# A change to a kernel

A Trainium2 kernel in Tile for eight cores. Each change is traced through the code before it is run; then its result is given, and at the end why.

## The inputs

From the reference program:

~~~python
D_MODEL = 1024
BATCH = 1
SEQ = 128
DEPTH = 2
DEC_BATCH = 1
DEC_SEQ = 512
PAST_LEN = 128
GRID_W = 64
CONV_W = 512
N_HEADS = 8
HEAD_DIM = 64
ATTN_W = N_HEADS * HEAD_DIM
POOL_W = 512
POOL_SIZES = (2, 4, 8, 16)
POOL_GROUP = POOL_W // len(POOL_SIZES)
N_BRANCH = 3
BRANCH_W = 512
WIN_H_MAX = 8
WIN_W = 16
Q_BLK_W = 16
K_BAND_W = Q_BLK_W + WIN_W
CTX_Q_BLOCK = 128
D_FF = 2816
CONV_K = 3
EPS = 1e-6
IN_W = 3 * CONV_W + 3 * ATTN_W + POOL_W + N_BRANCH * D_MODEL
kernel_name = "hybrid_diffusion_prefix_trunk_step"
F32 = jnp.float32
_drawn_inputs = setup_float32
def setup_float32(seed: int = 0) -> dict:
    key = jax.random.key(0)
    ks = jax.random.split(key, 24)
    nrm = jax.random.normal
    D = D_MODEL
    return {
        "x_prompt": nrm(ks[0], (BATCH, SEQ, D), F32),
        "x_sample": nrm(ks[1], (DEC_BATCH, DEC_SEQ, D), F32),
        "cache_kv": nrm(ks[2], (DEC_BATCH, DEPTH, 2, N_HEADS, PAST_LEN, HEAD_DIM), F32),
        "c": nrm(ks[3], (DEC_BATCH, D), F32),
        "c_ctx": nrm(ks[4], (D,), F32),
        "w_mod": nrm(ks[5], (DEPTH, D, 6 * D), F32) * (0.5 * D ** -0.5),
        "b_mod": nrm(ks[6], (DEPTH, 6 * D), F32) * 0.02,
        "g_norm1": 1.0 + 0.02 * nrm(ks[7], (DEPTH, D), F32),
        "g_norm2": 1.0 + 0.02 * nrm(ks[8], (DEPTH, D), F32),
        "w_in": nrm(ks[9], (DEPTH, D, IN_W), F32) * D ** -0.5,
        "conv_w": nrm(ks[10], (DEPTH, CONV_K, CONV_W), F32) * CONV_K ** -0.5,
        "rpb": nrm(ks[11], (DEPTH, N_HEADS, 2 * WIN_H_MAX - 1, 2 * WIN_W - 1), F32) * 0.1,
        "pool_w": nrm(ks[12], (DEPTH, len(POOL_SIZES), POOL_GROUP, POOL_GROUP), F32) * POOL_GROUP ** -0.5,
        "pool_scale": 1.0 + 0.02 * nrm(ks[13], (DEPTH, POOL_W), F32),
        "w_branch": nrm(ks[14], (DEPTH, N_BRANCH, BRANCH_W, D), F32) * BRANCH_W ** -0.5,
        "w_out": nrm(ks[15], (DEPTH, D, D), F32) * D ** -0.5,
        "ffn_w_up": nrm(ks[16], (DEPTH, D, 2 * D_FF), F32) * D ** -0.5,
        "ffn_conv": nrm(ks[17], (DEPTH, CONV_K, D_FF), F32) * CONV_K ** -0.5,
        "ffn_w_down": nrm(ks[18], (DEPTH, D_FF, D), F32) * D_FF ** -0.5,
        "g_final": 1.0 + 0.02 * nrm(ks[19], (D,), F32),
    }
def setup_float32(seed=0):
    import zlib
    import numpy as np
    out = dict(_drawn_inputs(seed))
    spreads = {}
    factors = {'cache_kv': 3.418,
     'g_norm1': 2.813,
     'g_norm2': 6.731,
     'rpb': 23.856,
     'pool_scale': 8.0,
     'g_final': 8.174}
    for name, (base, spread) in spreads.items():
        noise = np.random.default_rng([zlib.crc32(name.encode()), seed]).standard_normal(out[name].shape)
        drawn = base * np.exp(spread * noise) if base else spread * noise
        out[name] = __import__('jax').numpy.asarray(drawn.astype(out[name].dtype))
    for name, factor in factors.items():
        out[name] = (out[name] * factor).astype(out[name].dtype)
    return out
def setup_inputs():
    return {k: jnp.asarray(v).astype(jnp.bfloat16) for k, v in setup_float32(0).items()}
~~~

## The kernel

This version passes the check below. Parts that the changes do not touch are left out, as marked.

~~~python
import numpy as np
import ml_dtypes
import concourse.bass as bass
from concourse import mybir
ALL = ("core_a", "core_b", "hbm")
F32 = mybir.dt.float32
BF = mybir.dt.bfloat16
ACT = mybir.ActivationFunctionType
ALU = mybir.AluOpType
AX = mybir.AxisListType
G8 = [list(range(8))]
D = 1024
EPS = 1e-6
NEG = -1e30
def input_shard_spec():
    return {
        "cache_kv": (None, None, None, ALL, None, None),
        "c": (None, ALL),
        "c_ctx": (ALL,),
        "w_mod": (None, ALL, None),
        "g_norm2": (None, ALL),
        "g_final": (ALL,),
        "conv_w": (None, None, ALL),
        "rpb": (None, ALL, None, None),
        "w_branch": (None, None, None, ALL),
# ... lines 26 to 29 left out
def _pool_table():
    t = np.zeros((4, 128, 5, 144), np.float32)
    for g, w in enumerate((2, 4, 8, 16)):
        for N, tiles, base in ((512, 4, 0), (128, 1, 4)):
            for to in range(N):
                lo, hi = max(0, to - w // 2), min(N, to - w // 2 + w)
                for si in range(lo, hi):
                    i = si // 128
                    off = max(0, 128 * i - 8)
                    v = 1.0 / (hi - lo) - (1.0 if si == to else 0.0)
                    t[g, si - 128 * i, base + i, to - off] = v
    return t.astype(ml_dtypes.bfloat16)
def _mask_table():
    m = np.full((128, 3, 32), NEG, np.float32)
    for v, j in enumerate((0, 1, 3)):
        kb = min(max(j * 16 - 8, 0), 32)
        for q in range(128):
            qc = 16 * j + q % 16
            cs = min(max(qc - 8, 0), 48)
            for kk in range(32):
                if cs <= kb + kk < cs + 16:
                    m[q, v, kk] = 0.0
    return np.ascontiguousarray(m[::-1]).astype(ml_dtypes.bfloat16)
class Stream:
    pass
def kernel(tc, ins, outs):
    import contextlib
    nc = tc.nc
    V, A, T = nc.vector, nc.scalar, nc.tensor
    ET = mybir.EngineType
    pool_tab = nc.inline_tensor(_pool_table().reshape(4, 128, 720), name="pooltab")
    mask_tab = nc.inline_tensor(_mask_table().reshape(128, 96), name="masktab")
    ident_tab = nc.inline_tensor(np.eye(128, dtype=np.float32).astype(ml_dtypes.bfloat16), name="identtab")
    flip_tab = nc.inline_tensor(np.ascontiguousarray(np.eye(128, dtype=np.float32)[::-1]).astype(ml_dtypes.bfloat16), name="fliptab")
    rpb_pad = nc.dram_tensor("rpb_pad", [1024], BF)
    es = contextlib.ExitStack()
    with es:
        cp = es.enter_context(tc.sbuf_pool(name="const", bufs=1))
        wp = es.enter_context(tc.sbuf_pool(name="work", bufs=2))
        w1 = es.enter_context(tc.sbuf_pool(name="work1", bufs=1))
        xp = es.enter_context(tc.sbuf_pool(name="exch", bufs=1))
        pmm = es.enter_context(tc.psum_pool(name="pmm", bufs=5))
        pat = es.enter_context(tc.psum_pool(name="pat", bufs=3))
        es.enter_context(tc.manual_schedule(engines={ET.PE, ET.Activation, ET.DVE, ET.SP}))
        def psum_mm():
            return pmm.tile([128, 512], F32, name="mm")
        def psum_at():
            return pat.tile([128, 512], F32, name="at")
        def mm(out, lhsT, rhs, start, stop):
            return T.matmul(out, lhsT=lhsT, rhs=rhs, start=start, stop=stop, skip_group_check=True)
        AG = "R p f -> S p R f"
        sends = []
        def chain(i):
            if sends:
                tc.add_manual_dep(i, sends[-1].name, mybir.DependencyInfo(mybir.DependencyClass.NoSync, mybir.DependencyReason.DATA), reason="send order")
            sends.append(i)
        def exch(items, stream):
            with tc.collective(replica_groups=G8, shared_outs=[d for d, _, _ in items], sems=len(items), stream=stream) as cc:
                for k, (d, s, pat_) in enumerate(items):
                    sz = {"sizes": {"p": 16}} if "(p g)" in pat_ else {}
                    n = cc.remote_dma_broadcast_einops(d, s, remote_sem=cc.sems[k], repeat=pat_, **sz)
                    chain(nc.cur_bb.bb.instructions[-1])
                    cc.wait_inc(cc.sems[k], n, acquire=[d])
        flight = []
        def load(out, in_, depth=3, after=None):
            i = nc.sync.dma_start(out=out, in_=in_)
            dep = lambda o: tc.add_manual_dep(i.ins, o.ins.name, mybir.DependencyInfo(mybir.DependencyClass.Sync, mybir.DependencyReason.DATA), reason="pace")
            if len(flight) >= depth:
                dep(flight[-depth])
            if after is not None:
                dep(after)
            flight.append(i)
            return i
        cR = cp.tile([2, 128], BF, name="cR")
        A.dma_start(out=cR[0:1, :], in_=ins["c"][:, :])
        A.dma_start(out=cR[1:2, :], in_=ins["c_ctx"].rearrange("(o d) -> o d", o=1))
        ident = cp.tile([128, 128], BF, name="ident")
        A.dma_start(out=ident[:], in_=ident_tab[:, :])
        B2 = cp.tile([96, 128], BF, name="B2")
        A.dma_start(out=B2[:], in_=ins["b_mod"].rearrange("l (j d) -> (l j) d", d=128))
        R = cp.tile([64, 128], BF, name="R")
        V.memset(R[:], 0.0)
        A.dma_start(out=R[0:8, :], in_=ins["g_norm1"][0].rearrange("(k p) -> k p", p=128))
        wmod = [cp.tile([128, 48, 128], BF, name="wmod") for l in range(1)] * 2
        def load_wmod(l, q, **kw):
            return load(wmod[l][:, 8 * q:8 * q + 8, :].rearrange("p j d -> p (j d)"), ins["w_mod"][l][:, 1024 * q:1024 * q + 1024], **kw)
        for q in range(2):
            load_wmod(0, q, depth=4)
        S, P = Stream(), Stream()
        xn = xp.tile([128, 5, 1024], BF, name="xall", offset=0)
        for t in range(4):
            load(xn[:, t, :], ins["x_sample"][0, t * 128:(t + 1) * 128, :], depth=4)
        load(xn[:, 4, :], ins["x_prompt"][0], depth=4)
        pid = nc.sync.partition_id()
        flip = cp.tile([128, 128], BF, name="flip")
        rp1 = cp.tile([1, 1024], BF, name="rp1")
        V.memset(rp1[:], 0.0)
        nc.sync.dma_start(out=rp1[:, 32:32 + 930], in_=ins["rpb"].rearrange("l o r c -> o (l r c)"))
        def load_small():
            nc.sync.dma_start(out=R[9:11, :], in_=ins["g_norm2"][:, :])
            nc.sync.dma_start(out=R[11:12, :], in_=ins["g_final"].rearrange("(o d) -> o d", o=1))
            fc = ins["ffn_conv"].rearrange("l t d -> (l t) d")
            for m in range(3):
                w = 128 if m < 2 else 96
                nc.sync.dma_start(out=R[12 + 6 * m:18 + 6 * m, :w], in_=fc[:, m * 128:m * 128 + w])
            nc.sync.dma_start(out=R[30:38, :], in_=ins["pool_scale"].rearrange("l (g e) -> (l g) e", g=4))
            nc.sync.dma_start(out=R[38:44, :64], in_=ins["conv_w"].rearrange("l t d -> (l t) d"))
            nc.sync.dma_start(out=R[8:9, :], in_=ins["g_norm1"][1:2, bass.ds(pid * 128, 128)])
        G1F, G1O, G2O, GFO, FCV, PSC, CVW = 0, 8, 9, 11, 12, 30, 38
        for st, n, i, nm in ((S, 512, 0, "S"), (P, 128, 1, "P")):
            st.n, st.i, st.nm, st.nt = n, i, nm, n // 128
            st.h = cp.tile([128, 8, n], BF, name="h" + nm)
            st.u = [cp.tile([128, n + 2], BF, name="u%d" % m + nm) for m in range(3)]
            for t in st.u:
                nc.gpsimd.memset(t[:, 0:1], 0.0)
                nc.gpsimd.memset(t[:, n + 1:n + 2], 0.0)
            st.hm = cp.tile([64, n + 2], BF, name="hm" + nm)
            nc.gpsimd.memset(st.hm[:, 0:1], 0.0)
            nc.gpsimd.memset(st.hm[:, n + 1:n + 2], 0.0)
        wmf = wmod[0][:].rearrange("p j d -> p (j d)")
        xgs = [{k: wmf[:, o_:o_ + 8 * w_].rearrange("p (r f) -> p r f", r=8) for k, o_, w_ in (("A", 0, 256), ("B", 2048, 256), ("P", 4096, 128))},
               {k: cp.tile([128, 8, w_], BF, name="xg" + k)[:] for k, w_ in (("A", 258), ("B", 254), ("P", 128))}]
        ones = cp.tile([128, 128], BF, name="ones")
        V.memset(ones[:], 1.0)
        win, wbr, wout, wup, wdn, wp2, wb2, ckv, wbp, E, bmt = [], [], [], [], [], [], [], [], [], [], []
        for l in range(2):
            win.append(cp.tile([128, 8, 832], BF, name="win%d" % l))
            wbr.append(cp.tile([128, 2, 4, 128], BF, name="wbr%d" % l))
            wout.append(cp.tile([128, 8, 128], BF, name="wout%d" % l))
            wup.append(cp.tile([128, 8, 2, 352], BF, name="wup%d" % l))
            wdn.append(cp.tile([128, 8, 3, 128], BF, name="wdn%d" % l))
            wp2.append(wp2[0] if l else w1.tile([128, 4, 128], BF, name="wp2"))
            wb2.append(wb2[0] if l else w1.tile([128, 4, 128], BF, name="wb2"))
            ckv.append(cp.tile([128, 2, 64], BF, name="ckv%d" % l))
            wbp.append(cp.tile([128, 8, 128], BF, name="wbp%d" % l))
            E.append(cp.tile([128, 8, 48], BF, name="E%d" % l))
            bmt.append([cp.tile([128, 8, 32], BF, name="bm%d%d" % (l, v)) for v in range(3)])
        def load_win(l, secs, **kw):
            wi = ins["w_in"][l].rearrange("(k p) c -> p k c", p=128)
            for s in secs:
                if s < 7:
                    off = {0: 256, 3: 320, 1: 0, 4: 64, 2: 128, 5: 192, 6: 384}[s]
                    load(win[l][:, :, off:off + 64], wi[:, :, bass.ds(pid * 64 + s * 512, 64)], **kw)
                else:
                    b = s - 7
                    load(win[l][:, :, 448 + b * 128:576 + b * 128], wi[:, :, bass.ds(pid * 128 + 3584 + b * 1024, 128)], **kw)
                kw.pop("after", None)
        def load_ckv(l):
            load(ckv[l][:], ins["cache_kv"][0, l, :, 0, :, :].rearrange("v p d -> p v d"))
        def load_branch(l, **kw):
            wb = ins["w_branch"][l]
            load(wp2[l][:], ins["pool_w"][l].rearrange("g c e -> c g e"), **kw)
            load(wb2[l][:], wb[2].rearrange("(g e) c -> e g c", g=4))
            for b in range(2):
                load(wbr[l][:, b, :, :], wb[b].rearrange("(q g) c -> q g c", g=4))
        def load_out(l, **kw):
            load(wout[l][:], ins["w_out"][l].rearrange("(k p) c -> p k c", p=128), **kw)
        def load_up(l, **kw):
            wu = ins["ffn_w_up"][l].rearrange("(k p) (h c) -> p k h c", p=128, h=2)
            for kk in range(4):
                for h in range(2):
                    load(wup[l][:, 2 * kk:2 * kk + 2, h, :], wu[:, 2 * kk:2 * kk + 2, h, bass.ds(pid * 352, 352)], **kw)
                    kw.pop("after", None)
        def load_dn(l, **kw):
            wd = ins["ffn_w_down"][l].rearrange("(r q) c -> q r c", r=8)
            for m in range(3):
                w = 128 if m < 2 else 96
                load(wdn[l][:w, :, m, :], wd[m * 128:m * 128 + w, :, :], **kw)
                kw.pop("after", None)
        load_win(0, (1, 4, 2, 5, 0, 3), depth=4)
        nc.sync.dma_start(out=rpb_pad[:].rearrange("(o f) -> o f", o=1), in_=rp1[:])
        load_win(0, (6, 9), depth=4)
        mtab = cp.tile([128, 3, 32], BF, name="mtab")
        nc.sync.dma_start(out=mtab[:].rearrange("p a b -> p (a b)"), in_=mask_tab[:, :])
        def load_E(l):
            base = 32 + l * 465
            for r in range(8):
                src = bass.AP(rpb_pad, base + r * 31 - 16, [[1, 16], [31, 8], [1, 48]])
                nc.sync.dma_start(out=E[l][16 * r:16 * r + 16, :, :], in_=src)
        nc.sync.dma_start(out=flip[:], in_=flip_tab[:, :])
        load_E(0)
        btab = cp.tile([128, 5, 144], BF, name="btab")
        pidh = nc.sync.snap(pid // 2)
        load(btab[:].rearrange("p a b -> p (a b)"), pool_tab[bass.ds(pidh, 1), :, :].rearrange("o p f -> (o p) f"))
        load_ckv(0)
        load_win(0, (7,), depth=4)
        load_small()
        load_win(0, (8,), depth=4)
        for q in range(2, 6):
            load_wmod(0, q, depth=4)
        xo = win[1][:].rearrange("p k c -> p (k c)")[:, 0:640].rearrange("p (t d) -> p t d", t=5)
        load(xo[:, 0:4, :], ins["x_sample"][0, :, bass.ds(pid * 128, 128)].rearrange("(t p) d -> p t d", p=128))
        load(xo[:, 4, :], ins["x_prompt"][0, :, bass.ds(pid * 128, 128)])
        load_branch(0)
        load_out(0)
        pc = psum_at()
        pcb = pc[:].bitcast(BF)
        T.transpose(pcb[:, 0:2], cR[:, :], ident[0:2, 0:2])
        cf = cp.tile([128, 2], F32, name="cf")
        V.tensor_copy(cf[:], pcb[:, 0:2])
        cth = cp.tile([128, 2], F32, name="cth")
        A.activation(cth[:], cf[:], ACT.Tanh, scale=0.5)
        V.tensor_scalar(cth[:], cth[:], 1.0, 0.5, ALU.add, ALU.mult)
        cT = cp.tile([128, 2], BF, name="cT")
        V.tensor_tensor(cT[:], cth[:], cf[:], ALU.mult)
        C = cp.tile([128, 64], F32, name="C")
        bT = cp.tile([128, 96], F32, name="bT")
        msum, mod, av, gtv, shb, mg8 = [], [], [], [], [], []
        for l in range(2):
            msum.append(cp.tile([128, 6, 8, 2], F32, name="msum%d" % l))
            mod.append(cp.tile([128, 6, 2], F32, name="mod%d" % l))
            av.append(cp.tile([128, 2, 2], F32, name="av%d" % l))
            gtv.append(cp.tile([128, 2], F32, name="gtv%d" % l))
            shb.append(cp.tile([128, 2, 8, 2], BF, name="shb%d" % l))
            mg8.append(mg8[0] if l else [cp.tile([128, 8, 32], F32, name="mg8a"), cp.tile([128, 8, 64], F32, name="mg8b")])
        pidv = nc.vector.partition_id()
        def mods_send(l, q):
            ps = psum_at()
            lo, hi = (0, 16) if q == 0 else (16, 48)
            for jk in range(lo, hi):
                mm(ps[:, 2 * (jk - lo):2 * (jk - lo) + 2], wmod[l][:, jk, :], cT[:], True, True)
            w = 2 * (hi - lo)
            mp = w1.tile([128, w], F32, name="mp%d" % q)
            V.tensor_copy(mp[:], ps[:, 0:w])
            exch([(mg8[l][q][:], mp[:], AG)], "M")
        def mods_recv(l, q):
            lo, hi = (0, 16) if q == 0 else (16, 48)
            ms = msum[l][:].rearrange("p j k s -> p (j k s)")[:, 2 * lo:2 * hi]
            V.tensor_reduce(ms, mg8[l][q][:].rearrange("p r c -> p c r"), axis=AX.X, op=ALU.add)
            mj = msum[l][:].rearrange("p j k s -> p (j k) s")[:, lo:hi, :]
            V.tensor_tensor(mj, mj, bT[:, 48 * l + lo:48 * l + hi].unsqueeze(2).broadcast_to([128, hi - lo, 2]), ALU.add)
        def mods_own(l):
            V.tensor_copy(mod[l][:].unsqueeze(2), msum[l][:, :, bass.ds(pidv, 1), :])
            for i in range(2):
                g = C[:, G1O:G1O + 1] if i == 0 else C[:, G2O + l:G2O + l + 1]
                if (l, i) != (0, 0):
                    V.tensor_scalar(av[l][:, i, :], mod[l][:, 1 + 3 * i, :], 1.0, g, ALU.add, ALU.mult)
                    V.tensor_copy(shb[l][:, i, :, :], msum[l][:, 3 * i, :, :])
            V.tensor_scalar(gtv[l][:], mod[l][:, 2, :], 0.5, None, ALU.mult)
        bias = [[cp.tile([128, 6, 2], F32, name="bias%d%d" % (l, i)) for i in range(2)] for l in range(2)]
        hb = [cp.tile([128, 3, 2], F32, name="hb%d" % l) for l in range(2)]
        nc.gpsimd.memset(bias[0][0][:], 0.0)
        nc.gpsimd.memset(hb[0][:], 0.0)
        def make_bias(l, i):
            ps = psum_at()
# ... lines 275 to 288 left out
            else:
                pv = ps[:, 0:12].rearrange("p (h t s) -> p h t s", h=2, t=3)
                bv = b[:].rearrange("p (h t) s -> p h t s", h=2)
                V.tensor_copy(bv[:, :, 0:2, :], pv[:, :, 0:2, :])
                V.tensor_copy(bv[:96, :, 2, :], pv[:96, :, 2, :])
        def make_pool_w(l, between):
            pt_ = psum_at()
            ptb_ = pt_[:].bitcast(BF)
            for g in range(4):
                T.transpose(ptb_[:, g * 128:(g + 1) * 128], wp2[l][:, g, :], ident[:])
            pwT = w1.tile([128, 8, 2, 64], BF, name="pwT")
            for g in range(4):
                V.tensor_scalar(pwT[:, 2 * g:2 * g + 2, :, :],
                                ptb_[:, g * 128:(g + 1) * 128].rearrange("p (r c) -> p r c", r=2).unsqueeze(2).broadcast_to([128, 2, 2, 64]),
                                C[:, PSC + 4 * l + g:PSC + 1 + 4 * l + g], None, ALU.mult)
            between()
            for hf in range(2):
                ps = psum_at()
                for rr in range(4):
                    r = hf * 4 + rr
                    mm(ps[:, rr * 128:(rr + 1) * 128], pwT[:, r, :, :].rearrange("p a c -> p (a c)"), wb2[l][:, r // 2, :], True, True)
                A.copy(wbp[l][:, hf * 4:hf * 4 + 4, :].rearrange("p r c -> p (r c)"), ps[:])
        def make_biasmask(l):
            for v, o in enumerate((16, 8, 0)):
                nc.gpsimd.tensor_tensor(bmt[l][v][:], E[l][:, :, o:o + 32], mtab[:, v, :].unsqueeze(1).broadcast_to([128, 8, 32]), ALU.add)
        I32 = mybir.dt.int32
        def newton_rsqrt(src, nb, scale):
            m = wp.tile([128, 5], F32, name="nm")[:, :nb]
            y = wp.tile([128, 5], F32, name="ny")[:, :nb]
            h = wp.tile([128, 5], F32, name="nh")[:, :nb]
            t = wp.tile([128, 5], F32, name="nt")[:, :nb]
            V.tensor_scalar(m, src, scale, EPS, ALU.mult, ALU.add)
            V.tensor_scalar(y.bitcast(I32), m.bitcast(I32), -0.5, float(0x5F3759DF), ALU.mult, ALU.add)
            V.tensor_scalar(h, m, -0.5, None, ALU.mult)
# ... lines 323 to 327 left out
        sqb = {k: cp.tile([128, w_], BF, name="sq" + k) for k, w_ in (("A", 384), ("B", 256), ("P", 128))}
        sss = [{k: cp.tile([128, 8, 3], F32, name="ss%s%d" % (k, q)) for k in "ABP"} for q in range(2)]
        for k in "AB":
            nc.gpsimd.memset(sqb[k][:], 0.0)
        NB = {"A": 3, "B": 2, "P": 1}
        def norm_x(st, key, lo, hi, a):
            n = hi - lo
            x = st.x[:, lo:hi]
            A.activation(sqb[key][:, :n], x, ACT.Square)
            xa = w1.tile([128, 258], BF, name="xa" + key)
            V.tensor_scalar(xa[:, :n], x, a, None, ALU.mult)
            return xa
        def norm_send(q_, key, n, xa):
            nb = (n + 127) // 128
            ps = psum_at()
            for q in range(nb):
                mm(ps[:, q:q + 1], sqb[key][:, 128 * q:128 * q + 128], ones[:, 0:1], True, True)
            row = w1.tile([128, 3], F32, name="row" + key)
            V.tensor_copy(row[:, :nb], ps[:, 0:nb])
            exch([(sss[q_][key][:, :, 0:nb], row[:, 0:nb], AG), (xgs[q_][key][:, :, :n], xa[:, :n], AG)], key)
        def norm_stats(q_, key, n):
            nb = (n + 127) // 128
            tot = wp.tile([128, 3], F32, name="ntot")
            V.tensor_reduce(tot[:, :nb], sss[q_][key][:, :, 0:nb].rearrange("p r q -> p q r"), axis=AX.X, op=ALU.add)
            y = newton_rsqrt(tot[:, :nb], nb, 1.0 / D)
            dgs = w1.tile([128, NB[key], 128], BF, name="dgs" + key)
            for q in range(nb):
                w = min(128, n - 128 * q)
                V.tensor_scalar(dgs[:, q, :w], ident[:, :w], y[:, q:q + 1], None, ALU.mult)
            return dgs
        def norm_apply(q_, st, key, lo, hi, dgs):
            n = hi - lo
            pr_ = psum_at()
            for q in range((n + 127) // 128):
                w = min(128, n - 128 * q)
                mm(pr_[:, 128 * q:128 * q + w], ones[:], dgs[:, q, :w], True, True)
            rst = w1.tile([128, 258], BF, name="rst" + key)
            A.copy(rst[:, :n], pr_[:, :n])
            for k0, k1 in ((0, 2), (2, 8)):
                V.tensor_tensor(st.h[:, k0:k1, lo:hi], xgs[q_][key][:, k0:k1, :n], rst[:, :n].unsqueeze(1).broadcast_to([128, k1 - k0, n]), ALU.mult)
        def gemm(ps, lhs, rhs, ks=8):
            for k in range(ks):
                r = mm(ps, lhs(k), rhs(k), k == 0, k == ks - 1)
            return r
        def sm_head(ps, ncols):
            nmx = wp.tile([128, 1], F32, name="nmx")
            V.tensor_reduce(nmx[:], ps[:, :ncols], axis=AX.X, op=ALU.max, negate=True)
            pr = wp.tile([128, 384], BF, name="pr")
            sm = wp.tile([128, 1], F32, name="smx")
            A.activation(pr[:, :ncols], ps[:, :ncols], ACT.Exp, bias=nmx[:], accum_out=sm[:])
            return pr, sm
        def sm_norm(sm):
            rc = wp.tile([128, 1], F32, name="rc")
            V.reciprocal(rc[:], sm[:])
            dg = wp.tile([128, 128], BF, name="dg")
            V.tensor_scalar(dg[:], ident[:], rc[:], None, ALU.mult)
            return dg
        def sm_tr(pr, dg, ncols):
            pp = psum_at()
            for t in range(ncols // 128):
                mm(pp[:, t * 128:(t + 1) * 128], pr[:, t * 128:(t + 1) * 128], dg[:], True, True)
            pT = wp.tile([128, 384], BF, name="pT")
            A.copy(pT[:, :ncols], pp[:, :ncols])
            return pT
        def win_sec(st, l, ps, s, lo, hi, p0=0):
            return gemm(ps[:, p0 + lo:p0 + hi], lambda k: win[l][:, k, s * 128:s * 128 + 128], lambda k: st.h[:, k, lo:hi])
        def region(st, nm, shape, off):
            return xp.tile(shape, BF, name=nm, offset=off)
        def conv_y(st, l, pbq, q0):
            n, i, nm = st.n, st.i, st.nm
            b = bias[l][0]
            cw = lambda t: C[0:64, CVW + 3 * l + t:CVW + 1 + 3 * l + t]
            cy = w1.tile([64, n], BF, name="cy" + nm)
            cv = w1.tile([64, n], BF, name="cv" + nm)
            return [lambda: V.tensor_scalar(cy[:], st.hm[:, 0:n], cw(0), None, ALU.mult),
                    lambda: V.scalar_tensor_tensor(cy[:], st.hm[:, 1:n + 1], cw(1), cy[:], ALU.mult, ALU.add),
                    lambda: V.scalar_tensor_tensor(cy[:], st.hm[:, 2:n + 2], cw(2), cy[:], ALU.mult, ALU.add),
                    lambda: V.scalar_tensor_tensor(cv[:], pbq[0:64, q0:q0 + n], b[0:64, 2, i:i + 1], cy[:], ALU.add, ALU.mult)], cv
        def pool_pz(st, l, ps, c0):
            for t in range(st.nt):
                for k in range(8):
                    mm(ps[:, c0 + t * 64:c0 + (t + 1) * 64], st.h[:, k, t * 128:(t + 1) * 128], win[l][:, k, 384:448], k == 0, k == 7)
        def pool_band(st, pzs):
            n = st.n
            pd = psum_mm()
            tb = 0 if st.i == 0 else 4
            for t in range(st.nt):
                lo, hi = max(0, 128 * t - 8), min(n, 128 * t + 136)
                mm(pd[0:64, lo:hi], pzs[:, t, :], btab[:, tb + t, 0:hi - lo], t == 0, t == st.nt - 1)
            pl = w1.tile([128, n // 2], BF, name="pl" + st.nm)
            for hf in range(2):
                A.copy(pl[64 * hf:64 * hf + 64, :], pd[0:64, hf * (n // 2):(hf + 1) * (n // 2)])
            return pl
        def pool_proj(st, l, plg, outs_):
            for r in range(8):
                for hf in range(2):
                    mm(outs_[hf], wbp[l][64 * hf:64 * hf + 64, r, :], plg[64 * hf:64 * hf + 64, r, :], r == 0, r == 7)
        HALF = "R (p g) f -> S (R p) g f"
        def gates(st, l, b_):
            n, i, nm = st.n, st.i, st.nm
            pg = psum_mm()
            g = w1.tile([128, n], BF, name="g%d" % b_ + nm)
            st.g[b_] = g
            def piece(ks, lo=0, hi=n):
                for k in ks:
                    mm(pg[:, lo:hi], win[l][:, k, 448 + b_ * 128:576 + b_ * 128], st.h[:, k, lo:hi], k == 0, k == 7)
            def fin():
                A.activation(g[:], pg[:, :n], ACT.Tanh, bias=hb[l][:, b_, i:i + 1], scale=0.5)
            return piece, fin
        def mixer(l, norm_b, norm_p, hooks):
            run = lambda k: hooks.get(k, lambda: None)()
            b = bias[l][0]
            S.g, P.g = [None] * 3, [None] * 3
            pck, pbq, phv = psum_mm(), psum_mm(), psum_mm()
            cb = 256
            win_sec(S, l, pck, 0, 0, cb)
            if l == 0:
                norm_b[0]()
            win_sec(S, l, pbq, 2, 0, cb)
            win_sec(S, l, phv, 1, 0, cb)
            if l == 0:
                norm_b[1]()
            else:
                norm_b()
            ga, fa = gates(S, l, 2)
            if l == 1:
                ga(range(8), 0, cb)
                run("sec")
            r = win_sec(S, l, pck, 0, cb, 512)
            ck = w1.tile([128, 512], BF, name="ckS")
            A.activation(ck[:], pck[:], ACT.Identity, bias=b[:, 0, 0:1])
            if l == 0:
                norm_p()
            win_sec(S, l, pbq, 2, cb, 512)
            qT = w1.tile([128, 512], BF, name="qTS")
            V.tensor_scalar(qT[64:128, :].rearrange("p (j r q) -> p r j q", j=4, r=8),
                            pbq[64:128, :].rearrange("p (r j q) -> p r j q", r=8, j=4), b[64:128, 2, 0:1], 0.125, ALU.add, ALU.mult)
            ptv = psum_at()
            pvb = ptv[:].bitcast(BF)
            T.transpose(pvb[0:64, 512:640], ckv[l][:, 0, :], ident[:])
            ktc = w1.tile([128, 128], BF, name="ktc")
            V.tensor_copy(ktc[64:128, :], pvb[0:64, 512:640])
            win_sec(S, l, phv, 1, cb, 512)
            vb = w1.tile([128, 4, 8, 32], BF, name="vb")
            pa_ = phv[64:128, :]
            for j0 in range(2):
                o_ = vb[64:128, j0::2, :, :]
                i_ = bass.AP(pa_.tensor, pa_.offset + 8 * j0, [list(pa_.ap[0]), [24, 2], [64, 8], [1, 32]])
                A.activation(o_, i_, ACT.Identity, bias=b[64:128, 1, 0:1])
            def score(j):
                kb = min(max(16 * j - 8, 0), 32)
                v = (0, 1, 1, 2)[j]
                sc = psum_at()
                mm(sc[:, 0:256], flip[:], bmt[l][v][:].rearrange("p a b -> p (a b)"), True, False)
                ql = qT[64:128, 128 * j:128 * j + 128]
                kr = ck[64:128, :].rearrange("p (r c) -> p r c", c=64)[:, :, kb:kb + 32]
                mm(sc[:, 0:256], ql, kr, False, False)
                mm(sc[:, 256:384], ql, ktc[64:128, :], False, True)
                return sc
            po = [None, None]
            vn = w1.tile([128, 8, 64], BF, name="vnS")
            def pv(j, pT):
                for t in range(3):
                    vt = vn[:, 2 * j + t, :] if t < 2 else ckv[l][:, 1, :]
                    pv.last = mm(po[j // 2][64:128, (j % 2) * 128:(j % 2) * 128 + 128], vt, pT[:, t * 128:(t + 1) * 128], t == 0, t == 2)
            at = w1.tile([64, 512], BF, name="atS")
            def at_out(q):
                V.tensor_copy(at[:, q * 256:(q + 1) * 256].rearrange("p (r j q) -> p r j q", r=8, j=2),
                              po[q][64:128, 0:256].rearrange("p (j r q) -> p r j q", j=2, r=8))
                exch([(S.atg[q][:], at[:, q * 256:(q + 1) * 256], HALF)], "AB"[q])
            plg = region(S, "plgS", [128, 8, 256], 0)
            S.atg = [region(S, "atg%dS" % q, [128, 4, 256], 4096 + 2048 * q) for q in range(2)]
            cvg = region(S, "cvgS", [128, 4, 512], 8192)
            h0 = sm_head(score(0), 384)
            h1 = sm_head(score(1), 384)
            V.scalar_tensor_tensor(S.hm[:, 1:513], phv[0:64, :], b[0:64, 1, 0:1], ck[0:64, :], ALU.add, ALU.mult)
# ... lines 504 to 506 left out
            pzs = w1.tile([128, 4, 64], BF, name="pzsS")
# ... lines 508 to 517 left out
            pl = pool_band(S, pzs)
            exch([(plg[:], pl[:], AG)], "C")
            d1 = sm_norm(h1[1])
            if l == 0:
                ga(range(0, 4))
            else:
                ga(range(0, 8), cb, 512)
                norm_p()
            po[0] = psum_mm()
            pv(0, T0)
            T1 = sm_tr(h1[0], d1, 384)
            cops, cv = conv_y(S, l, pbq, 0)
            cops[0]()
            h3 = sm_head(score(3), 384)
            d2 = sm_norm(h2[1])
            if l == 0:
                ga(range(4, 8))
            pv(1, T1)
            at_out(0)
            fa()
            T2 = sm_tr(h2[0], d2, 384)
            cops[1]()
            gb, fb = gates(S, l, 0)
            gb(range(0, 4))
            run("mod0")
            d3 = sm_norm(h3[1])
            po[1] = psum_mm()
            pv(2, T2)
            T3 = sm_tr(h3[0], d3, 384)
            cops[2]()
            gb(range(4, 8))
            fb()
            pv(3, T3)
            cops[3]()
            exch([(cvg[:], cv[:], HALF)], "C")
            at_out(1)
            load_up(l, depth=2, after=pv.last)
            load_dn(l, depth=2)
            gc, fc_ = gates(S, l, 1)
            make_pool_w(l, lambda: gc(range(0, 8)))
            fc_()
            run("own")
            p2 = [psum_mm(), psum_mm()]
            pool_proj(S, l, plg, [p[:, :256] for p in p2])
            t2 = w1.tile([128, 512], BF, name="gt2S")
            for hf in range(2):
                V.scalar_tensor_tensor(t2[:, 256 * hf:256 * hf + 256], S.g[2][:, 256 * hf:256 * hf + 256], 1.0, p2[hf][:, :256], ALU.add, ALU.mult)
            p0 = psum_mm()
            for a in range(4):
                mm(p0[:], wbr[l][:, 0, a, :], cvg[:, a, :], a == 0, a == 3)
            t0 = w1.tile([128, 512], BF, name="gt0S")
            V.scalar_tensor_tensor(t0[:], S.g[0][:], 1.0, p0[:], ALU.add, ALU.mult)
            m1 = w1.tile([128, 512], BF, name="m1S")
            V.tensor_tensor(m1[:], t2[:], t0[:], ALU.add)
            p1 = psum_mm()
            for q in range(2):
                for a in range(4):
                    mm(p1[:].rearrange("p (r c) -> p r c", r=8)[:, :, 32 * q:32 * q + 32], wbr[l][:, 1, a, :],
                       S.atg[q][:, a, :].rearrange("p (r c) -> p r c", r=8), a == 0, a == 3)
            t1 = w1.tile([128, 512], BF, name="gt1S")
            m2 = w1.tile([128, 512], BF, name="m2S")
            mgs = []
            for q, s_ in enumerate((slice(0, 258), slice(258, 512))):
                w_ = s_.stop - s_.start
                V.scalar_tensor_tensor(t1[:, s_], S.g[1][:, s_], 1.0, p1[:, s_], ALU.add, ALU.mult)
                V.tensor_tensor(m2[:, s_], m1[:, s_], t1[:, s_], ALU.add)
                mg = region(S, "mg%dS" % q, [128, 8, w_], 12288 + 4128 * q)
                exch([(mg[:], m2[:, s_], AG)], "AB"[q])
                mgs.append(mg)
            pp_ = psum_mm()
            for s in range(3):
                win_sec(P, l, pp_, s, 0, 128, 128 * s)
            pool_pz(P, l, pp_, 384)
            ckP = w1.tile([128, 128], BF, name="ckP")
            A.activation(ckP[:], pp_[:, 0:128], ACT.Identity, bias=b[:, 0, 1:2])
            pzsP = w1.tile([128, 1, 64], BF, name="pzsP")
            A.copy(pzsP[:].rearrange("p t c -> p (t c)"), pp_[:, 384:448])
            qTP = w1.tile([128, 128], BF, name="qTP")
            V.tensor_scalar(qTP[64:128, :], pp_[64:128, 256:384], b[64:128, 2, 1:2], 0.125, ALU.add, ALU.mult)
            vT = w1.tile([128, 128], BF, name="vTP")
# ... lines 598 to 607 left out
            kv = w1.tile([128, 2, 64], BF, name="kvP")
# ... lines 609 to 612 left out
            x1 = w1.tile([128, 512], F32, name="x1S")
# ... lines 614 to 625 left out
            TP = sm_tr(hP[0], dP, 128)
# ... lines 627 to 634 left out
            atP = w1.tile([64, 128], BF, name="atP")
# ... lines 636 to 641 left out
            atgP = region(P, "atgP", [128, 4, 128], 24640)
            exch([(plgP[:], plP[:], AG), (atgP[:], atP[:], HALF), (cgP[:], cvP[:], HALF)], "P")
            def p_branch():
                p_branch_(l, plgP, atgP, cgP)
            return p_branch
        def p_branch_(l, plgP, atgP, cgP):
# ... lines 648 to 653 left out
            for b_ in (2, 1, 0):
                t = w1.tile([128, 128], BF, name="gt%dP" % b_)
                if b_ < 2:
                    V.scalar_tensor_tensor(t[:], P.g[b_][:], 1.0, pq[:, b_ * 128:(b_ + 1) * 128], ALU.add, ALU.mult)
                else:
                    V.scalar_tensor_tensor(t[:, 0:64], P.g[b_][:, 0:64], 1.0, pq[:, 256:320], ALU.add, ALU.mult)
                    V.scalar_tensor_tensor(t[:, 64:128], P.g[b_][:, 64:128], 1.0, pq2[:, 320:384], ALU.add, ALU.mult)
                ts.append(t)
            m1P = w1.tile([128, 128], BF, name="m1P")
            V.tensor_tensor(m1P[:], ts[0][:], ts[1][:], ALU.add)
            m2P = w1.tile([128, 128], BF, name="m2P")
            V.tensor_tensor(m2P[:], m1P[:], ts[2][:], ALU.add)
            mgP = region(P, "mgP", [128, 8, 128], 20544)
            exch([(mgP[:], m2P[:], AG)], "P")
            P.mg = mgP
        def p_out(l):
            mgP = P.mg
            pmP = psum_at()
            gemm(pmP[:, 0:128], lambda k: wout[l][:, k, :], lambda k: mgP[:, k, :])
            x1P = w1.tile([128, 128], F32, name="x1P")
            V.scalar_tensor_tensor(x1P[:], pmP[:, 0:128], gtv[l][:, 1:2], P.x[:], ALU.mult, ALU.add)
            P.x = x1P
            xaP = norm_x(P, "P", 0, 128, av[l][:, 1, 1:2])
            norm_send(1, "P", 128, xaP)
        CH = {"A": (S, 0, 258, 0, 256), "B": (S, 258, 512, 256, 512), "P": (P, 0, 128, 0, 128)}
        first = {}
        def ffn_up(l, key, hooks={}):
# ... lines 681 to 683 left out
            for m in range(3):
# ... lines 685 to 688 left out
                A.activation(u[:w, 1 + ulo:1 + uhi], pu[:w, :uhi - ulo], ACT.Identity, bias=b[:w, m, i:i + 1])
                pv = psum_mm()
                gemm(pv[:w, :n], lambda k: wup[l][:, k, 1, m * 128:m * 128 + w], lambda k: st.h[:, k, lo:hi])
                cw = lambda t: C[0:w, FCV + 6 * m + 3 * l + t:FCV + 1 + 6 * m + 3 * l + t]
                t0 = wp.tile([128, 258], BF, name="t0")
# ... lines 694 to 696 left out
                ge = wp.tile([128, 258], BF, name="ge")
                A.activation(ge[:w, :n], t0[:w, :n], ACT.Gelu_apprx_tanh)
                ac = wp.tile([128, 256], BF, name="ac")
                V.scalar_tensor_tensor(ac[:w, :n], pv[:w, :n], b[:w, 3 + m, i:i + 1], ge[:w, :n], ALU.add, ALU.mult)
                exch([(actg[0:w, m, :, :], ac[:w, :n], AG)], key + str(m))
                if m == 0:
                    first[key] = r
# ... lines 704 to 706 left out
        def ffn_down(l, key, actg, hook=None):
# ... lines 708 to 716 left out
            if key != "B":
                st.x2 = w1.tile([128, st.n], F32, name="x2" + st.nm)
            V.scalar_tensor_tensor(st.x2[:, lo:hi], pd[:, :n], mod[l][:, 5, i:i + 1], st.x[:, lo:hi], ALU.mult, ALU.add)
            return q
        tiny = cp.tile([1, 1], F32, name="tiny")
        V.memset(tiny[:], 0.0)
        def warm(func):
            A.activation(tiny[:], tiny[:], func)
        fin_pending = []
        def final_send(st, t, key):
            sl = slice(t * 128, (t + 1) * 128)
            xf = wp.tile([128, 128], BF, name="xf")
            V.tensor_scalar(xf[:], st.x2[:, sl], C[:, GFO:GFO + 1], None, ALU.mult)
            sq = wp.tile([128, 128], BF, name="sqf")
            A.activation(sq[:], st.x2[:, sl], ACT.Square)
            px = psum_at()
            mm(px[:, 256:257], sq[:], ones[:, 0:1], True, True)
            T.transpose(px[:].bitcast(BF)[:, 0:128], xf[:], ident[:])
            xt = wp.tile([128, 128], BF, name="xt")
            V.tensor_copy(xt[:], px[:].bitcast(BF)[:, 0:128])
            sf = wp.tile([128, 1], F32, name="sf")
            V.tensor_copy(sf[:], px[:, 256:257])
            slot = t if st.i == 0 else 4
            g = win[0][:].rearrange("p k c -> p (k c)")[:, 1024 * slot:1024 * slot + 1024].rearrange("p (r c) -> p r c", r=8)
            sg = cp.tile([128, 8, 1], F32, name="sg%d" % slot)
            exch([(sg[:], sf[:], AG), (g, xt[:], AG)], key)
            fin_pending.append((st, t, g, sg))
        def final_recv():
            st, t, g, sg = fin_pending.pop(0)
            tot = wp.tile([128, 1], F32, name="tot")
            V.tensor_reduce(tot[:], sg[:].rearrange("p r o -> p (r o)"), axis=AX.X, op=ALU.add)
            tot = newton_rsqrt(tot[:], 1, 1.0 / D)
            slot = t if st.i == 0 else 4
            y = wmod[0][:, 8 * slot:8 * slot + 8, :]
            V.tensor_scalar(y, g, tot, None, ALU.mult)
            o = outs[1] if st.i == 0 else outs[0]
            nc.sync.dma_start(out=o[0, t * 128:(t + 1) * 128, :], in_=y.rearrange("p r d -> p (r d)"))
        mods_send(0, 0)
        pt = psum_at()
        ptb = pt[:].bitcast(BF)
        T.transpose(ptb[:, 0:96], B2[:, :], ident[0:96, 0:96])
        T.transpose(ptb[:, 128:136], R[0:8, :], ident[0:8, 0:8])
        V.tensor_copy(bT[:], ptb[:, 0:96])
        V.tensor_copy(C[:, 0:8], ptb[:, 128:136])
        ssq = cp.tile([128, 5], F32, name="ssq")
        junk = xp.tile([128, 1024], BF, name="junk", offset=10240)
        junk2 = xp.tile([128, 1024], BF, name="junk2", offset=12288)
        def sq_v(t):
            V.scalar_tensor_tensor(junk2[:], xn[:, t, :], 1.0, xn[:, t, :], ALU.mult, ALU.mult, accum_out=ssq[:, t:t + 1])
        def sq_a(t):
            A.activation(junk[:], xn[:, t, :], ACT.Square, accum_out=ssq[:, t:t + 1])
        dg0 = win[1][:].rearrange("p k c -> p (k c)")[:, 640:1280].rearrange("p (t d) -> p t d", t=5)
        sh = lambda k, i: msum[0][:, 0, k, i:i + 1]
        a0 = cp.tile([128, 8, 2], F32, name="a0")
        def rows(lo, hi):
            rs = newton_rsqrt(ssq[:, lo:hi], hi - lo, 1.0 / D)
            for t in range(lo, hi):
                V.tensor_scalar(dg0[:, t, :], ident[:], rs[:, t - lo:t - lo + 1], None, ALU.mult)
        def half_t(q, kp):
            px = psum_at() if kp % 2 else psum_mm()
            for kk in range(2):
                for t in range(2):
                    k = 2 * kp + kk
                    mm(px[:, kk * 256 + t * 128:kk * 256 + (t + 1) * 128], xn[:, 2 * q + t, k * 128:(k + 1) * 128], dg0[:, 2 * q + t, :], True, True)
            return px
        def half_e(q, kp, px, eng):
            for kk in range(2):
                k = 2 * kp + kk
                o_, i_ = S.h[:, k, 256 * q:256 * q + 256], px[:, kk * 256:kk * 256 + 256]
                if eng == "A":
                    A.activation(o_, i_, ACT.Identity, bias=sh(k, 0), scale=a0[:, k, 0:1])
                else:
                    V.tensor_scalar(o_, i_, a0[:, k, 0:1], sh(k, 0), ALU.mult, ALU.add)
# ... lines 790 to 802 left out
        def start_b0():
            pB.extend(half_t(1, kp) for kp in range(2))
            half_e(1, 0, pB[0], "V")
            half_e(1, 1, pB[1], "A")
        def start_b1():
            pB.extend(half_t(1, kp) for kp in range(2, 4))
            half_e(1, 2, pB[2], "V")
            half_e(1, 3, pB[3], "A")
            rows(4, 5)
        def start_p():
            for hf in range(2):
                px = psum_at()
                for kk in range(4):
                    k = 4 * hf + kk
                    mm(px[:, kk * 128:(kk + 1) * 128], xn[:, 4, k * 128:(k + 1) * 128], dg0[:, 4, :], True, True)
                for kk in range(4):
                    k = 4 * hf + kk
                    if hf:
                        A.activation(P.h[:, k, :], px[:, kk * 128:(kk + 1) * 128], ACT.Identity, bias=sh(k, 1), scale=a0[:, k, 1:2])
                    else:
                        V.tensor_scalar(P.h[:, k, :], px[:, kk * 128:(kk + 1) * 128], a0[:, k, 1:2], sh(k, 1), ALU.mult, ALU.add)
        def late_consts():
            pt2 = psum_at()
            ptb2 = pt2[:].bitcast(BF)
            T.transpose(ptb2[:, 0:64], R[:, :], ident[0:64, 0:64])
            V.tensor_copy(C[:], ptb2[:, 0:64])
        make_biasmask(0)
        kvgs = [cp.tile([128, 8, 128], BF, name="kvg%d" % l) for l in range(2)]
        def own_x():
            for st, t0_ in ((S, 0), (P, 4)):
                px = psum_at()
                pxb = px[:].bitcast(BF)
                for t in range(st.nt):
                    T.transpose(pxb[:, t * 128:(t + 1) * 128], xo[:, t0_ + t, :], ident[:])
                st.x = w1.tile([128, st.n], F32, name="x2" + st.nm)
                V.tensor_copy(st.x[:], pxb[:, :st.n])
        def npp0():
            start_p()
            late_consts()
        def own0():
            own_x()
        hold = {}
        for l in range(2):
            if l == 0:
                p_branch = mixer(0, (start_b0, start_b1), npp0, {"own": own0, "mod0": lambda: mods_send(0, 1), "mods": lambda: (mods_recv(0, 1), mods_own(0))})
            else:
                def nb():
                    norm_apply(0, S, "B", 256, 512, norm_stats(0, "B", 256))
                def npp():
                    norm_apply(0, P, "P", 0, 128, norm_stats(0, "P", 128))
                p_branch = mixer(1, nb, npp, {})
            hold["B"] = norm_stats(1, "B", 254)
            def hkA0():
                norm_apply(1, S, "B", 258, 512, hold["B"])
                if l == 0:
                    for q in range(6):
                        load_wmod(1, q, depth=2, after=first["A"] if q == 0 else None)
                    load_win(1, (1, 4, 2, 5, 0, 3, 6, 9, 7, 8), depth=2)
                    load_E(1)
                    load_ckv(1)
            def hkA2():
                p_branch()
                exch([(kvgs[l][:], P.kv[:].rearrange("p v d -> p (v d)"), AG)], "M")
            ga_ = ffn_up(l, "A", {0: hkA0, 2: hkA2})
            def hkB0():
                if l == 0:
                    mods_send(1, 0)
                    mods_send(1, 1)
                    make_biasmask(1)
            def hkB2():
                if l == 0:
                    mods_recv(1, 0)
                    mods_recv(1, 1)
                    mods_own(1)
            gb_ = ffn_up(l, "B", {0: hkB0, 1: lambda: p_out(l), 2: hkB2})
            for v in range(2):
                nc.sync.dma_start(out=outs[2][0, l, v].rearrange("h p d -> p h d"),
                                  in_=kvgs[l][:].rearrange("p h (v d) -> p h v d", v=2)[:, :, v, :])
            ffn_down(l, "A", ga_)
            if l == 0:
                xs = S.x
                S.x = S.x2
                xaA = norm_x(S, "A", 0, 256, av[1][:, 0, 0:1])
                S.x = xs
                norm_apply(1, P, "P", 0, 128, norm_stats(1, "P", 128))
                gp_ = ffn_up(l, "P", {0: lambda: norm_send(0, "A", 256, xaA)})
                warm(ACT.Exp)
                hold["A"] = norm_stats(0, "A", 256)
                q = ffn_down(0, "B", gb_)
                load_branch(1, depth=2, after=q)
                load_out(1, depth=2)
                S.x = S.x2
                xaB = norm_x(S, "B", 256, 512, av[1][:, 0, 0:1])
# ... lines 896 to 912 left out
~~~

## The check

Each version is built for the chip and then run in the instruction-level simulator with its race detector on. The run must end, and the outputs must be finite and agree with the reference within bounds. A version can fail by a data race, a semaphore race, a deadlock, NaN or inf, wrong values, a read of memory that it has not written, or a refusal by the build. The simulator fills memory that was never written with NaN and refuses most reads of bytes that still belong to an earlier tile. Tile gives a tile its slot at its first write; tiles of one tag take their slots in the order in which the code first writes them, while other ready work may be reordered; a deadlock over slots is found when the kernel is built.

## Change 1, to the kernel above

~~~diff
--- before.py
+++ after.py
@@ -83,13 +83,19 @@
             if sends:
                 tc.add_manual_dep(i, sends[-1].name, mybir.DependencyInfo(mybir.DependencyClass.NoSync, mybir.DependencyReason.DATA), reason="send order")
             sends.append(i)
-        def exch(items, stream):
+        groups = []
+        def exch(items, stream, lag=2):
+            n0 = len(nc.cur_bb.bb.instructions)
             with tc.collective(replica_groups=G8, shared_outs=[d for d, _, _ in items], sems=len(items), stream=stream) as cc:
+                if len(groups) >= lag:
+                    for i in nc.cur_bb.bb.instructions[n0:]:
+                        tc.add_manual_dep(i, groups[-lag].name, mybir.DependencyInfo(mybir.DependencyClass.NoSync, mybir.DependencyReason.DATA), reason="ready order")
                 for k, (d, s, pat_) in enumerate(items):
                     sz = {"sizes": {"p": 16}} if "(p g)" in pat_ else {}
                     n = cc.remote_dma_broadcast_einops(d, s, remote_sem=cc.sems[k], repeat=pat_, **sz)
                     chain(nc.cur_bb.bb.instructions[-1])
                     cc.wait_inc(cc.sems[k], n, acquire=[d])
+            groups.append(sends[-1])
         flight = []
         def load(out, in_, depth=3, after=None):
             i = nc.sync.dma_start(out=out, in_=in_)
@@ -126,15 +132,18 @@
         V.memset(rp1[:], 0.0)
         nc.sync.dma_start(out=rp1[:, 32:32 + 930], in_=ins["rpb"].rearrange("l o r c -> o (l r c)"))
         def load_small():
-            nc.sync.dma_start(out=R[9:11, :], in_=ins["g_norm2"][:, :])
-            nc.sync.dma_start(out=R[11:12, :], in_=ins["g_final"].rearrange("(o d) -> o d", o=1))
+            def small(out, in_):
+                chain(nc.gpsimd.dma_start(out=out, in_=in_).ins)
+            small(rpb_pad[:].rearrange("(o f) -> o f", o=1), rp1[:])
+            small(R[9:11, :], ins["g_norm2"][:, :])
+            small(out=R[11:12, :], in_=ins["g_final"].rearrange("(o d) -> o d", o=1))
             fc = ins["ffn_conv"].rearrange("l t d -> (l t) d")
             for m in range(3):
                 w = 128 if m < 2 else 96
-                nc.sync.dma_start(out=R[12 + 6 * m:18 + 6 * m, :w], in_=fc[:, m * 128:m * 128 + w])
-            nc.sync.dma_start(out=R[30:38, :], in_=ins["pool_scale"].rearrange("l (g e) -> (l g) e", g=4))
-            nc.sync.dma_start(out=R[38:44, :64], in_=ins["conv_w"].rearrange("l t d -> (l t) d"))
-            nc.sync.dma_start(out=R[8:9, :], in_=ins["g_norm1"][1:2, bass.ds(pid * 128, 128)])
+                small(out=R[12 + 6 * m:18 + 6 * m, :w], in_=fc[:, m * 128:m * 128 + w])
+            small(out=R[30:38, :], in_=ins["pool_scale"].rearrange("l (g e) -> (l g) e", g=4))
+            small(out=R[38:44, :64], in_=ins["conv_w"].rearrange("l t d -> (l t) d"))
+            load_E(0, small)
         G1F, G1O, G2O, GFO, FCV, PSC, CVW = 0, 8, 9, 11, 12, 30, 38
         for st, n, i, nm in ((S, 512, 0, "S"), (P, 128, 1, "P")):
             st.n, st.i, st.nm, st.nt = n, i, nm, n // 128
@@ -197,23 +206,21 @@
                 load(wdn[l][:w, :, m, :], wd[m * 128:m * 128 + w, :, :], **kw)
                 kw.pop("after", None)
         load_win(0, (1, 4, 2, 5, 0, 3), depth=4)
-        nc.sync.dma_start(out=rpb_pad[:].rearrange("(o f) -> o f", o=1), in_=rp1[:])
         load_win(0, (6, 9), depth=4)
         mtab = cp.tile([128, 3, 32], BF, name="mtab")
         nc.sync.dma_start(out=mtab[:].rearrange("p a b -> p (a b)"), in_=mask_tab[:, :])
-        def load_E(l):
+        def load_E(l, dma):
             base = 32 + l * 465
             for r in range(8):
                 src = bass.AP(rpb_pad, base + r * 31 - 16, [[1, 16], [31, 8], [1, 48]])
-                nc.sync.dma_start(out=E[l][16 * r:16 * r + 16, :, :], in_=src)
+                dma(out=E[l][16 * r:16 * r + 16, :, :], in_=src)
         nc.sync.dma_start(out=flip[:], in_=flip_tab[:, :])
-        load_E(0)
+        nc.sync.dma_start(out=R[8:9, :], in_=ins["g_norm1"][1:2, bass.ds(pid * 128, 128)])
         btab = cp.tile([128, 5, 144], BF, name="btab")
         pidh = nc.sync.snap(pid // 2)
         load(btab[:].rearrange("p a b -> p (a b)"), pool_tab[bass.ds(pidh, 1), :, :].rearrange("o p f -> (o p) f"))
         load_ckv(0)
         load_win(0, (7,), depth=4)
-        load_small()
         load_win(0, (8,), depth=4)
         for q in range(2, 6):
             load_wmod(0, q, depth=4)
@@ -222,6 +229,9 @@
         load(xo[:, 4, :], ins["x_prompt"][0, :, bass.ds(pid * 128, 128)])
         load_branch(0)
         load_out(0)
+        load_dn(0)
+        load_up(0, depth=2)
+        load_E(1, nc.sync.dma_start)
         pc = psum_at()
         pcb = pc[:].bitcast(BF)
         T.transpose(pcb[:, 0:2], cR[:, :], ident[0:2, 0:2])
@@ -468,6 +478,9 @@
             ktc = w1.tile([128, 128], BF, name="ktc")
             V.tensor_copy(ktc[64:128, :], pvb[0:64, 512:640])
             win_sec(S, l, phv, 1, cb, 512)
+            if l == 1:
+                load_dn(1, depth=2, after=r)
+                load_up(1, depth=2)
             vb = w1.tile([128, 4, 8, 32], BF, name="vb")
             pa_ = phv[64:128, :]
             for j0 in range(2):
@@ -551,8 +564,6 @@
             cops[3]()
             exch([(cvg[:], cv[:], HALF)], "C")
             at_out(1)
-            load_up(l, depth=2, after=pv.last)
-            load_dn(l, depth=2)
             gc, fc_ = gates(S, l, 1)
             make_pool_w(l, lambda: gc(range(0, 8)))
             fc_()
@@ -752,6 +763,7 @@
             o = outs[1] if st.i == 0 else outs[0]
             nc.sync.dma_start(out=o[0, t * 128:(t + 1) * 128, :], in_=y.rearrange("p r d -> p (r d)"))
         mods_send(0, 0)
+        load_small()
         pt = psum_at()
         ptb = pt[:].bitcast(BF)
         T.transpose(ptb[:, 0:96], B2[:, :], ident[0:96, 0:96])
@@ -858,7 +870,6 @@
                     for q in range(6):
                         load_wmod(1, q, depth=2, after=first["A"] if q == 0 else None)
                     load_win(1, (1, 4, 2, 5, 0, 3, 6, 9, 7, 8), depth=2)
-                    load_E(1)
                     load_ckv(1)
             def hkA2():
                 p_branch()
~~~

### Trace

1. The hunks, in order.
- `exch`: adds a `groups` list and `lag=2`. Instructions emitted on entry to a collective get a NoSync edge from `groups[-lag]`.
- `load_small`: the DMAs move from `nc.sync` to `nc.gpsimd`, each passed to `chain`. It gains the `rpb_pad` write and `load_E(0, small)`, and loses the `R[8:9]` load.
- The old `rpb_pad` write on `nc.sync` goes.
- `load_E(l, dma)` takes the issuing call. The early `load_E(0)` goes, and `R[8:9]` is loaded on `nc.sync` in its place.
- The early `load_small()` call goes.
- After `load_out(0)` come `load_dn(0)`, `load_up(0, depth=2)` and `load_E(1, nc.sync.dma_start)`.
- In `mixer`, the layer 1 `load_dn` and `load_up` come after the third section. The old pair after `at_out(1)` goes.
- `load_small()` is called after `mods_send(0, 0)`.
- `load_E(1)` goes from `hkA0`.
No tile shape, tag or PSUM pool changes.

2. `exch` with lag 2. For the first and second groups, `len(groups)` is 0 and 1, so no edge is added. The third group's entry instructions follow the send of group 1. A middle group n follows the last send of group n-2, and the final group does the same. Could cores wait on each other in a ring? Group n's ready signals wait for send n-2, which needs the peers' ready signals n-2, and the added edge puts those behind send n-4. The index falls at every hop from group to group, by two over a ready-order edge, down to groups with no edge, so the printed edges form no ring.

3. `groups.append(sends[-1])` after the collective: `sends[-1]` is that group's last send, because `chain` ran in the item loop. The `small` DMAs enter `sends` but not `groups`. After `mods_send(0, 0)`, they follow its send on the GpSimd queue, and the next exchange's send follows them. A NoSync edge gives order without a completion wait, and neither DMA is asked to supply the other's data through that edge.

4. Operands of the moved small loads: all are plain BF to BF copies between DRAM and SBUF. The Trainium skill's DMA page permits direct DMAs from GpSimd; transposes are what it excludes there. `R` is 64 rows, and the destinations are rows 9:11, 11, 12:30, 30:38 and 38:44. Row 8 comes from sync, where `pid` is already set. The memset of `R` precedes all of these. `late_consts`, which transposes `R[:, :]`, is called later from `npp0`, so its rows are written earlier in the program.

5. `R[0:8]` is transposed straight after `load_small()`. Its writer is the Activation-queue DMA at the top, and the small loads touch other rows. The closing line is `A.dma_start(out=R[0:8, :], ...)`.

6. `rpb_pad` needs its writer and readers set in program order. The old order was `rp1` load, write of `rpb_pad` on sync, `load_E(0)`, and much later `load_E(1)`. The new write is the first `small` in `load_small`, and the definition itself issues nothing. Its only call follows `mods_send(0, 0)`, near the start of the main flow.

7. The new `load_E(1, nc.sync.dma_start)` sits after `load_up(0, depth=2)` and before `pc = psum_at()`. That is earlier in the program than `load_small()`. For r=0, its source is `bass.AP(rpb_pad, 497 - 16, [[1, 16], [31, 8], [1, 48]])`, so offset 481 on; for r=4 it starts at 605; for r=7 at 698. The last element is at 698+15+217+47 = 977, inside 1024. All eight read `rpb_pad` with no earlier write in the traced program.

8. Could dependency tracking turn the order around? Tile follows accesses in traced order. A read traced first and a write traced later give a write-after-read edge, so the write waits for the eight reads. No manual edge makes the reads wait for the write. The reads also sit on SP, a manually scheduled engine, at that place. Whatever is in `rpb_pad` at that moment is therefore its initial fill.

9. Does that extra wait stall the machine? The GpSimd write waits for the SP reads, which come after loads of `wmod`, `win`, `wout`, `wdn[0]` and `wup[0]`. Those depend on `flight` pacing and on input DRAM, not on an exchange. The queue drains, and the delay costs time only.

10. `load_E(0, small)` follows the `rpb_pad` write in the trace, so it has a true read-after-write dependency. E[0] is sound. `make_biasmask(0)` comes later and reads E[0].

11. What E[1] carries: `dma_start` moves the NaN fill of `rpb_pad` into all 128 partitions of `E[1]`, [128, 8, 48]. No later code rewrites it, because `load_E(1)` in `hkA0` is removed. `make_biasmask(1)` adds E[1] to `mtab`; NaN plus a finite value or -1e30 is NaN in every `bmt[1][v]`. `score(j)` in layer 1 then multiplies `flip` with it, and the Exp and normalisation carry NaN on to the sample output.

12. The remaining moves. `load_dn(0)` and `load_up(0)` write `wdn0` and `wup0`, which have no earlier reader or alias in the printed lines. In layer 1, `after=r` names the section matmul bound just above, and `wdn1` and `wup1` are separate tiles from layer 0's. `ffn_up` and `ffn_down` are partly left out, but the loads precede their calls.

13. Weighing: the exchange lag is the subtlest edit, and its descending index closes it. The fault of steps 7 to 11 occurs on every schedule. It begins as a read of an unwritten DRAM scratch. Because the simulator fills such memory with NaN, and `rpb_pad` is not a tile slot with an earlier owner, the expected first report is NaN on the way to layer 1. A report naming the unwritten read itself is the nearest alternative.

Verdict before the run: it produces NaN or inf (chance of passing: 4 in 100).

### Result

The version produced NaN or inf.

~~~text
concourse.bass_interp.WorkerFailure: Worker process crashed during simulation: 1 (exit code 1), 2 (exit code 1), 3 (exit code 1), 4 (exit code 1), 5 (exit code 1), 6 (exit code 1), 7 (exit code 1), 8 (exit code 1)
Worker 1 raised bass_rust.NonfiniteError: rpb_pad has 6144 nan elements, 100%
(The other workers' errors are in this exception's `raised`, and on stderr.)
~~~

## Trying a fix

Steps 6 to 8 found this fault. The count of 6144, 100%, is one `load_E(1)` read of `rpb_pad`: 16 x 8 x 48 elements. A repair must trace those reads after the write of `rpb_pad`; moving the call keeps both queues as the change chose.

~~~diff
--- before.py
+++ after.py
@@ -232,5 +232,4 @@
         load_dn(0)
         load_up(0, depth=2)
-        load_E(1, nc.sync.dma_start)
         pc = psum_at()
         pcb = pc[:].bitcast(BF)
@@ -765,4 +764,5 @@
         mods_send(0, 0)
         load_small()
+        load_E(1, nc.sync.dma_start)
         pt = psum_at()
         ptb = pt[:].bitcast(BF)
~~~

All sixteen reads of `rpb_pad` now follow its write, so Tile makes them wait for it. The new risk is that SP stands behind a GpSimd write chained after the first send. That send needs `wmod` slices and `c`, whose loads all come earlier, so no ring forms. `E[1]` keeps its own tile and is still written before `make_biasmask(1)`. A fault in the moved weight loads or the lagged ready signals could still have been hidden. Chance of passing: 84 in 100.

The patched version passed the check.

The run confirms that reading `rpb_pad` after its write cures the fault in the simulator; the patched version was not run on a chip. The patch keeps the lag, the GpSimd small loads and the moved weight loads, none of which was tested alone. It gives up the place of the `E[1]` reads before `pc = psum_at()`: SP now waits at them for the GpSimd write. The old place in `hkA0` would also follow that write.

## Why change 1 failed

The rule comes from the code: the DRAM scratch `rpb_pad` must be written before `load_E` reads it, and dependencies follow traced order. The original kernel wrote it on `nc.sync` ahead of both `load_E` calls, and that order protected it.

On a chip the harm is real by the code (not run): `E[1]` would take whatever bytes `rpb_pad` held, and the layer 1 bias would rest on them unless an earlier run had left the right data there.

The trace in hindsight. The forecast was right, and by the right cause. Steps 6 to 8 decided it. The addresses recount: 32 + 465 - 16 = 481, then 605 and 698, and the last element is 977. Step 11's path through `bmt[1][v]` and Exp was not run, since the simulator stopped at the read of `rpb_pad`. Step 13 expected the first report to be NaN "on the way to layer 1"; it came at the source of that path. The patched version keeps the lag, the chained small loads and the moved weight loads, which supports steps 2, 3 and 12 in the simulator only. It does not test step 9: the GpSimd write is still there, but the layer 1 reads now wait for it, the reverse of the wait that step judges.

To carry over. When a change moves a write or a read of a scratch buffer, compare the write with each read in program order. For an access inside a helper, what counts is where the helper is called, not where it is defined.
